# A change to a kernel

A Trainium2 kernel in raw Bass. Each change is traced through the code before it is run; then its result is given, and at the end why.

## The inputs

From the reference program:

~~~python
D_MODEL = 1024
BATCH = 1
SEQ = 512
DEPTH = 1
MIX_WIDTH = D_MODEL
GMLP_WIDTH = MIX_WIDTH // 2
RWKV_WIDTH = MIX_WIDTH - GMLP_WIDTH
HEAD_DIM = 64
GMLP_HEADS = GMLP_WIDTH // HEAD_DIM
RWKV_HEADS = RWKV_WIDTH // HEAD_DIM
CHUNK = 128
DECAY_LORA = 32
ICLR_LORA = 32
GATE_LORA = 96
RWKV_PROJ = 3 * RWKV_WIDTH + DECAY_LORA + ICLR_LORA + GATE_LORA
IN_WIDTH = 2 * GMLP_WIDTH + RWKV_PROJ
N_GROUPS = 4
EXPERTS_PER_GROUP = 8
N_EXPERTS = N_GROUPS * EXPERTS_PER_GROUP
TOP_K = 2
EXPERT_HIDDEN = 512
MOE_BLOCK = 128
RMS_EPS = 1e-6
LN_EPS = 1e-5
GN_EPS = 64e-5
DEPTH_2 = 2
PLE_DIM = 256
N_EVEN = (DEPTH_2 + 1) // 2
N_ODD = DEPTH_2 // 2
SSD_HEADS = 16
SSD_HEAD_DIM = 64
SSD_INNER = SSD_HEADS * SSD_HEAD_DIM
SSD_GROUPS = 2
SSD_HPG = SSD_HEADS // SSD_GROUPS
SSD_STATE = 128
SSD_CONV = 4
SSD_CHUNK = 128
SSD_XBC = SSD_INNER + 2 * SSD_GROUPS * SSD_STATE
SC_DIM = 1024
SC_CONV = 3
MIX_IN = SSD_INNER + SSD_XBC + SSD_HEADS + 3 * SC_DIM
MIX_OUT = SSD_INNER + SC_DIM
def setup_inputs(seed=0):
    out = dict(first_inputs(seed))
    for name, value in second_inputs(seed + 1).items():
        if name != "x":
            out[name + "_2"] = value
    return out
def setup_inputs(seed=0):
    import zlib
    import numpy as np
    out = dict(_drawn_inputs(seed))
    spreads = {}
    factors = {'ada_b': 4.974,
     'norm1_g': 3.462,
     'gmlp_ln_w': 7.621,
     'gmlp_ln_b': 29.05,
     'gmlp_bs': 3.46,
     'rwkv_w2': 6.962,
     'rwkv_a0': 2.727,
     'rwkv_k_k': 26.138,
     'rwkv_k_a': 5.449,
     'rwkv_gn_w': 27.071,
     'rwkv_gn_b': 46.335,
     'norm2_g': 3.524,
     'router_group_b': 8.0,
     'router_expert_b': 22.628,
     'ssd_conv_b_2': 8.0,
     'ssd_d_2': 4.399,
     'ssd_norm_w_2': 29.595,
     'b_qkv_2': 8.0,
     'attn_sinks_2': 8.0,
     'b_o_2': 5.052,
     'b_ple_gate_2': 8.0}
    for name, (base, spread) in spreads.items():
        noise = np.random.default_rng([zlib.crc32(name.encode()), seed]).standard_normal(out[name].shape)
        drawn = base * np.exp(spread * noise) if base else spread * noise
        out[name] = jnp.asarray(drawn.astype(out[name].dtype))
    for name, factor in factors.items():
        out[name] = (out[name] * factor).astype(out[name].dtype)
    return out
~~~

## The kernel

This version passes the check below. Parts that the changes do not touch are left out, as marked.

~~~python
from contextlib import ExitStack
import numpy as np
import concourse.bass as bass
from concourse import mybir
ALU = mybir.AluOpType
ACT = mybir.ActivationFunctionType
AX = mybir.AxisListType
F32 = mybir.dt.float32
I32 = mybir.dt.int32
F32R = mybir.dt.float32r
P = 128
SEQ = 512
D = 1024
KT = D // P
NCH = SEQ // P
HD = 64
LEVELS = 7
RAW = 4
RING = 8
UNIT = 2048
# ... lines 21 to 29 left out
FT = FF // P
# ... lines 31 to 44 left out
def every(v):
    v = np.asarray(v).reshape(-1)
    return np.broadcast_to(v, (P, v.size))
# ... lines 48 to 88 left out
def gm2(a):
    out = np.zeros((P, 4, 512), np.float32)
    bs = np.asarray(a["gmlp_bs"][0])
    for j in range(4):
        for o in range(2):
# ... lines 94 to 99 stand in the diff
    out = np.empty((N_EXP, 6, P, UNIT), np.float32)
    for n, key in enumerate(("moe_w_gate", "moe_w_up", "moe_w_down")):
# ... lines 102 to 109 left out
    def mat(group, key, layer, columns, k0=0, nk=KT):
# ... lines 111 to 164 left out
PLAN, N_FIRST = dense_plan()
MOE_UNITS = 6 * N_EXP
SPLIT_UNITS = [i for i, p in enumerate(PLAN) if p[0][0] not in ("ada",)]
SPLIT_NO = {i: n for n, i in enumerate(SPLIT_UNITS)}
UNITS_OF = {}
for _i, (_g, _nk, _nc, _) in enumerate(PLAN):
    UNITS_OF.setdefault(_g, []).append((_i, _nk, _nc))
# ... lines 172 to 177 stand in the diff
    a += [("ks", j) for j in range(4)] + [("bon", j) for j in range(4)] + [("lp", n) for n in range(4)]
    def four(name, d):
        return [(name, d, q) for q in range(4)]
    def two(name, d, lv):
# ... lines 182 to 195 stand in the diff
    a += [("bct", c) for c in range(4)] + [("xst", c, h) for c in range(4) for h in range(2)]
    a += [("cb", g) for g in range(2)]
# ... lines 198 to 206 left out
        for which in ("mix", "ffn"):
            a += [("lnm", which, layer), ("lnv", which, layer), ("lnb", which, layer)]
    return a
AUX = aux_plan()
# ... lines 211 to 217 stand in the diff
            a += [(n, k) for n in ("q", "oa") for k in range(KT)]
        a += [(("gu", layer), k) for k in range(KT)] + [(("hid", layer), j) for j in range(FT)]
# ... lines 220 to 231 left out
        self.eng, self.sem, self.n = eng, sem, 0
# ... lines 233 to 236 left out
def last_unit(group):
    return UNITS_OF[group][-1][0]
def build(nc, x_t, params, w_dense, p_t, w_moe, out_t, stop=None):
    ctx = ExitStack()
    with ctx:
        at_byte = [SBUF_AT]
        def sb(name, cols_):
            at = at_byte[0]
            at_byte[0] += -(-cols_ * 4 // 32) * 32
            return nc.alloc_sbuf_tensor_at(name, [P, cols_], F32, offset=at)
        sem = Named(nc, ctx)
        ring = sb("ring", RING * UNIT)
        ring_r = nc.alloc_sbuf_tensor_at("ring_r", [P, 4 * UNIT], F32R, offset=SBUF_AT + RAW * UNIT * 4)
        par = sb("par", N_PAR)
        masks = sb("masks", 12 * P)
# ... lines 252 to 257 left out
        psD = ctx.enter_context(nc.psum_tensor("psD", [P, 2, 2, 512], F32))
        psA = ctx.enter_context(nc.psum_tensor("psA", [P, 4, 512], F32))
        ident, ones, blk = (masks[:, P * i:P * i + P] for i in range(3))
# ... lines 261 to 264 left out
        def pc(name, j=None, n=1):
            lo, w = PCOL[name]
            return par[:, lo:lo + w] if j is None else par[:, lo + j:lo + j + n]
        def flat(lo, n):
            return arena[:, lo:lo + n]
        def area(lo, tiles):
            return arena[:, lo:lo + tiles * SEQ].rearrange("p (k t) -> p k t", k=tiles)
        X, H, SQA, YC = area(0, 8), area(4096, 8), area(8192, 8), area(22528, 8)
        XF, SQAF = flat(0, 4096), flat(8192, 4096)
        o = 12288
        A, C, E, KK, R, K, V = (area(4096 + 2048 * i, 4) for i in range(7))
        AF, CF, EF, KKF, RF, KF, VF = (flat(4096 + 2048 * i, 2048) for i in range(7))
# ... lines 277 to 290 stand in the diff
        AR = flat(10240, 4096).rearrange("p (a j c t) -> p j c a t", a=2, j=4, c=4)
        def ring_of(u, nk, nco):
            lo = (u % RAW) * UNIT
            return ring[:, lo:lo + nk * nco].rearrange("p (k n) -> p k n", k=nk)
        def bank(name):
            return psA[:, AUX_NO[name] % 4, :]
        def dbank(group):
            return psD[:, GROUP_NO[group] % 2, :, :]
        def ready(eng, name):
            eng.wait_ge(sem("aux_ready"), AUX_NO[name] + 1)
        def freed(name):
            return sem(f"aux_free{AUX_NO[name] % 4}")
        def group_ready(eng, group):
            eng.wait_ge(sem("units_done"), last_unit(("zv",) if group[0] == "zv" else group) + 1)
        def group_freed(group):
            return sem(f"pair_free{GROUP_NO[group] % 2}")
# ... lines 307 to 317 left out
        def parts(hi, lo, tiles):
            return area_r(hi, tiles), area_r(lo, tiles)
# ... lines 320 to 330 left out
        def part_ready(eng, name, k):
            eng.wait_ge(sem("x_lo"), PART_NO[(name, k)] + 1)
        def part_hi_ready(eng, name, k):
            eng.wait_ge(sem("x_hi"), PART_NO[(name, k)] + 1)
        g1_at, g2_at = ((RAW + 2 * (SPLIT_NO[last_unit(g)] % 2)) * UNIT for g in (("zu", 1), ("zu", 0)))
        G1, G2 = ring[:, g1_at:g1_at + UNIT], ring[:, g2_at:g2_at + UNIT].rearrange("p (k n) -> p k n", k=4)
# ... lines 337 to 339 left out
        MODC = psD[:, 1, 1, 0:16]
        LM = {5: CF[:, 0:1024], 6: flat(19456, 1024)}
        UI = CF[:, 1024:2048]
        LOW, INV, STEP = CF[:, 0:1024], CF[:, 1024:2048], flat(sp + 2048, 256)
# ... lines 344 to 365 stand in the diff
            return psA[:, at:at + 2, :]
# ... lines 367 to 384 left out
        at = [0]
# ... lines 386 to 431 left out
        PARTS = 3
# ... lines 433 to 462 left out
            sp_.wait_ge(sem("units_done"), N_FIRST)
# ... lines 464 to 604 left out
            act.wait_ge(sem("units_done"), N_FIRST)
# ... lines 606 to 884 left out
                pe.wait_ge(sem(f"pair_free{n}"), sum(1 for g in GROUPS[:GROUP_NO[("w_out", 3)] + 1]
                                                     if GROUP_NO[g] % 2 == n))
# ... lines 887 to 990 left out
        DT = [flat(21504 + 512 * i, 512) for i in range(8)]
# ... lines 992 to 1024 left out
        ATS = flat(26880, 64 * 8)
# ... lines 1026 to 1407 left out
                   .then_inc(sem("x_lo"), 1)
# ... lines 1409 to 1456 left out
                                                 ALU.add, ALU.subtract).then_inc(sem("x_lo"), 1)
# ... lines 1458 to 1500 left out
                                          ALU.subtract).then_inc(sem("x_lo"), 1)
# ... lines 1502 to 1584 left out
        def second_tensor(pe, aux, filled, dense, colsum, weights, product, tile_of, spread_stat):
# ... lines 1586 to 1687 left out
                    pe.nop().then_inc(sem("units_done"), 1)
# ... lines 1689 to 1708 left out
            for layer in range(2):
# ... lines 1710 to 1723 left out
                    mm.then_inc(sem("units_done"), 1)
# ... lines 1725 to 1763 left out
                for half in range(2):
                    for j in GATE_TILES[half]:
                        dense(("gu", layer, j), xr, at=("gu", layer) if j == 0 else None)
                    for j in range(4):
                        dense(("down", layer, half, j),
                              lambda k: (HID_P[0][:, k % HS, :], HID_P[1][:, k % HS, :]),
                              at=("hid", layer) if j == 0 else None, order=lambda k, half=half: FT // 2 * half + k)
# ... lines 1771 to 1782 left out
        def _(sp_):
# ... lines 1784 to 1786 left out
            def load(i):
                _, nk, nco, _ = PLAN[i]
# ... lines 1789 to 1792 left out
                        sp_.wait_ge(sem("units_done"), i - RAW + 1)
# ... lines 1794 to 1796 left out
            for i in range(N_FIRST):
# ... lines 1798 to 1801 left out
                if i == last_unit(("zu", 1)) + RAW:
                    for n, h in ((1, 0), (0, 1)):
                        at = g1_at if n == 0 else g2_at
                        sp_.wait_ge(sem("units_done"), last_unit(("zu", h)) + 1)
# ... lines 1806 to 1816 left out
        def _(pool):
            step = Steps(pool, sem("pool_step"))
# ... lines 1819 to 1847 left out
            def heads_map(dst):
                for c in range(NCH):
                    rows_ = slice(32 * c, 32 * c + 32)
                    step(pool.tensor_copy(dst[rows_].rearrange("p (h d) -> p h d", h=8),
                                          ident[rows_, 32 * c:32 * c + 8].unsqueeze(2).to_broadcast([32, 8, HD])))
            heads_map(HEADS)
            pool.nop().then_inc(sem("consts"), 1)
            pool.wait_ge(sem("ar"), 4)
            step(pool.memset(INV, 0.0))
# ... lines 1857 to 1863 stand in the diff
                               pattern=[[0, 8], [1, P]], channel_multiplier=-1).then_inc(sem("ws_causal"), 1)
            for d in range(1, NCH):
                ready(pool, ("u", d - 1, 6, 1))
                for p0, p1, t0, t1 in FILLED_XI:
                    step(pool.memset(XI[p0:p1].rearrange("p (h t) -> p h t", h=8)[:, :, t0:t1], 0.0))
                if d >= 2:
                    chain_ready(pool, "sa", d - 2)
# ... lines 1871 to 1879 stand in the diff
            if stop == 2:
# ... lines 1881 to 1883 left out
        def _(act):
            step = Steps(act, sem("act_step"))
            roots = [0]
            def root(ap):
                roots[0] += 1
                act.wait_ge(sem("root_in"), roots[0])
                act.activation(ap, ap, ACT.Sqrt).then_inc(sem("root_out"), 1)
            def cut(n):
                u = SPLIT_UNITS[n]
                _, nk, nco, _ = PLAN[u]
                loaded(act, u)
                if n >= 2:
                    act.wait_ge(sem("units_done"), SPLIT_UNITS[n - 2] + 1)
                act.activation(parts_of(u, nk, nco)[0], ring_of(u, nk, nco), ACT.Copy).then_inc(sem("w_hi"), 1)
            ahead = Ahead(cut)
            ahead.limit = last_unit(("zu", 1))
            def x_hi(dst, src, **kw):
                act.activation(dst, src, ACT.Identity if kw else ACT.Copy, **kw).then_inc(sem("x_hi"), 1)
            act.wait_ge(sem("x_in"), 16)
            act.activation(SQAF, XF, ACT.Square).then_inc(sem("sq1"), 1)
            act.wait_ge(sem("par_in"), 32)
            def mod_row(c, j, at, dst):
                n_ = ("mr", c, j)
                ready(act, n_)
                act.activation(dst[:, 256 * at:256 * at + 256], bank(n_)[:, 0:256], ACT.Copy)\
                   .then_inc(freed(n_), 1)
# ... lines 1910 to 1914 left out
            for k in range(KT):
                act.wait_ge(sem("gains"), 2)
                act.activation(H[:, k, :], H[:, k, :], ACT.Identity, scale=gain[:, k:k + 1],
                               bias=mod[:, k:k + 1]).then_inc(sem("h1"), 1)
                act.wait_ge(sem("h1"), k + 1)
# ... lines 1920 to 1939 left out
            act.activation(EF, KKF, ACT.Square).then_inc(sem("kk_sq"), 1)
            lora(("lora_wa",), 64, 0, 12)
            act.wait_ge(sem("shift_b"), 5)
            act.activation(LO[0:32, 0, :], LO[0:32, 0, :], ACT.Tanh).then_inc(sem("lora_act"), 1)
            halves("r", 0, R, 0)
            root(NORM)
            for j in range(4):
                ready(act, ("wl", j))
                act.activation(C[:, j, :], bank(("wl", j)), ACT.Sigmoid, bias=pc("w0", j))\
                   .then_inc(freed(("wl", j)), 1)
                ready(act, ("al", j))
                act.activation(A[:, j, :], bank(("al", j)), ACT.Sigmoid, bias=pc("a0", j))\
                   .then_inc(freed(("al", j)), 1)
# ... lines 1953 to 1960 left out
            halves("v", 0, V, 8)
            halves("v", 1, V, 8)
# ... lines 1963 to 1968 stand in the diff
                act.activation(VTOK[:, 2 * h:2 * h + 2, :], dbank(("zv", h)), ACT.Gelu_apprx_tanh)\
                   .then_inc(group_freed(("zv", h)), 1)
            ahead.leave(("zv", 1))
            root(small[:, 48:52])
# ... lines 1973 to 1976 left out
            def diagonals(d):
                act.wait_ge(sem("consts"), d + 3)
# ... lines 1979 to 1982 left out
            def by_tokens(d):
                for nm, buf in (("vt", VTK), ("bt", BTK), ("kt", KTK)):
                    ready(act, (nm, d))
                    if d > 0:
                        chain_ready(act, "st", d - 1)
                    act.activation(buf, bank((nm, d)), ACT.Copy).then_inc(freed((nm, d)), 1)
            def halfway(d, lv):
                for q in range(2):
# ... lines 1991 to 1996 stand in the diff
            for d in range(NCH + 1):
                if d < NCH:
# ... lines 1999 to 2007 stand in the diff
                if d == 0:
                    mod_row(1, 0, 0, MROW)
                halfway(d, 5)
# ... lines 2011 to 2016 stand in the diff
                halfway(d, 6)
# ... lines 2018 to 2032 stand in the diff
            moe_act(act, step, root, ahead, x_hi)
            if stop == 2:
                return
            second_act(act, step, root, ahead, x_hi)
        @block.vector
        def _(dve):
# ... lines 2039 to 2045 left out
            def ask_root():
                asked[0] += 1
                dve.nop().then_inc(sem("root_in"), 1)
                return asked[0]
            def inverse(count, ap):
                dve.wait_ge(sem("root_out"), count)
                step(dve.reciprocal(ap, ap))
            def take(name, ins):
                ins.then_inc(freed(name), 1)
                dve.wait_ge(freed(name), AUX_NO[name] // 4 + 1)
# ... lines 2056 to 2060 left out
            def cut(n):
                u = SPLIT_UNITS[n]
                _, nk, nco, _ = PLAN[u]
                hi, lo_ = parts_of(u, nk, nco)
                dve.wait_ge(sem("w_hi"), n + 1)
                dve.tensor_tensor(lo_, ring_of(u, nk, nco), hi, ALU.subtract).then_inc(sem("w_lo"), 1)
            ahead = Ahead(cut)
            ahead.limit = last_unit(("zu", 1))
            def x_lo(name, k, both, src):
                part_hi_ready(dve, name, k)
                dve.tensor_tensor(both[1][:, k, :], src, both[0][:, k, :], ALU.subtract).then_inc(sem("x_lo"), 1)
# ... lines 2072 to 2079 left out
            for k in range(KT):
                ins = dve.tensor_tensor(H[:, k, :], X[:, k, :], small[:, :], ALU.mult)
# ... lines 2082 to 2112 left out
            def by_chunk():
                inverse(ask_root(), NORM)
                step(dve.tensor_tensor(NORM_C.rearrange("p (c t) -> p c t", c=NCH),
                                       NORM.unsqueeze(1).to_broadcast([P, NCH, P]),
                                       PICK[:, 0:NCH].unsqueeze(2).to_broadcast([P, NCH, P]), ALU.mult))
                dve.nop().then_inc(sem("norm"), 1)
# ... lines 2119 to 2185 left out
            for b in range(4):
                rows_ = slice(32 * b, 32 * b + 32)
                step(dve.transpose(low[rows_], small_blocks[rows_, b % 2]))
            for n in range(4):
                dve.nop().then_inc(freed(("lp", n)), 1)
            dve.wait_ge(sem("consts"), 2)
# ... lines 2192 to 2202 left out
            dve.transpose(INV_T.rearrange("p (k i) -> p i k", i=32), inv).then_inc(sem("lm"), 1)
            dve.wait_ge(sem("lm"), 1)
            st6, agg = small[:, 0:24], small[:, 32:40]
            for h in range(2):
                dve.wait_ge(group_freed(("zv", h)), GROUP_NO[("zv", h)] // 2 + 1)
# ... lines 2208 to 2219 left out
            def mixed(k):
                n_ = ("gm", k)
                if k == 0:
                    dve.wait_ge(sem("gm2_in"), 16)
                    for h in range(2):
                        dve.wait_ge(group_freed(("zu", h)), GROUP_NO[("zu", h)] // 2 + 1)
                ready(dve, n_)
                bs = G2[:, 0, :].rearrange("p (j t) -> p j t", j=4)
# ... lines 2228 to 2234 stand in the diff
                n_ = ("mo", c, i)
                ready(dve, n_)
                lo = 16 + 8 * c + 4 * i
                dve.tensor_tensor(mod[:, lo:lo + 4], bank(n_)[:, 0:4], pc("ada_b", lo, 4), ALU.add)\
                   .then_inc(freed(n_), 1)
            def diagonals(d):
                dve.wait_ge(sem("consts"), d + 3)
                for b in range(4):
                    step(dve.transpose(diagonal(XI, b), inverse_of(d, b)))
            def masked(nm, d, q, ops):
# ... lines 2245 to 2248 left out
                for i in range(2):
                    dve.nop().then_inc(freed((nm, d, q + i)), 1)
            def both(m):
# ... lines 2252 to 2284 left out
            def level_6(d):
                for q in range(2):
# ... lines 2287 to 2289 left out
                    take(n_, dve.tensor_tensor(XTS[d % 2][:, qs], XTS[d % 2][:, qs], bank(n_), ALU.add))
                    dve.nop().then_inc(sem("x_new"), 1)
            def new_state(c):
# ... lines 2293 to 2300 stand in the diff
                if c > 0:
# ... lines 2302 to 2343 stand in the diff
                for b in range(2):
                    j = 2 * h + b
                    dve.scalar_tensor_tensor(X[:, j, :], dbank(("w_out", h))[:, b, :], mod[:, 16 + j:17 + j],
                                             X[:, j, :], ALU.mult, ALU.add).then_inc(sem("x_mixed"), 1)
                dve.wait_ge(sem("x_mixed"), 2 * h + 2)
                dve.nop().then_inc(group_freed(("w_out", h)), 1)
# ... lines 2350 to 2357 left out
        def _(pe):
            done_aux = [0]
            def aux(name):
                n = done_aux[0]
                assert AUX[n] == name, (AUX[n], name)
                done_aux[0] += 1
                if n >= 4:
                    pe.wait_ge(sem(f"aux_free{n % 4}"), n // 4)
                return psA[:, n % 4, :]
            def filled(mm):
                mm.then_inc(sem("aux_ready"), 1)
            def weights(u, nk, nco):
                pe.wait_ge(sem("w_lo"), SPLIT_NO[u] + 1)
                return parts_of(u, nk, nco)
            def product(out, w, x, start, stop_):
                for i, (a, b) in enumerate(((1, 0), (0, 1), (0, 0))):
                    mm = pe.matmul(out, w[a], x[b], start=start and i == 0, stop=stop_ and i == 2)
                return mm
# ... lines 2376 to 2379 left out
            def dense(group, rhs, widths=(P, P), at=None, order=lambda k: k, part=None):
                n = GROUP_NO[group]
                if n >= 2 and part != 1:
                    pe.wait_ge(sem(f"pair_free{n % 2}"), n // 2)
                if part != 1:
                    keep_clock(psD[:, n % 2, 0, :], WARM.get(at, 0))
                units = UNITS_OF[group]
                k0, total = 0, sum(nk for _, nk, _ in units)
                for i, (u, nk, nco) in enumerate(units):
                    if part is not None and i != part:
                        k0 += nk
                        continue
                    w = weights(u, nk, nco)
                    offs = [sum(widths[:b]) for b in range(len(widths))]
                    def column(b, k):
                        off, width = offs[b], widths[b]
                        return product(psD[0:width, n % 2, b, :], [v[:, k, off:off + width] for v in w],
                                       rhs(order(k0 + k)), k0 + k == 0, k0 + k == total - 1)
                    if at is not None:
                        for k in range(nk):
                            part_ready(pe, at, order(k0 + k))
                            for b in range(len(widths)):
                                mm = column(b, k)
                    else:
                        for b in range(len(widths)):
                            for k in range(nk):
                                mm = column(b, k)
                    mm.then_inc(sem("units_done"), 1)
                    k0 += nk
            def tile_of(both):
                return lambda k: (both[0][:, k, :], both[1][:, k, :])
# ... lines 2411 to 2424 left out
            def modulation(c, j, unit):
                out = aux(("mr", c, j))
                u, nk, nco = UNITS_OF[("ada", unit)][0]
                loaded(pe, u)
                w = ring_of(u, nk, nco)
                at = PCOL["c"][0]
# ... lines 2431 to 2433 left out
                mm.then_inc(sem("units_done"), 1)
# ... lines 2435 to 2441 left out
            pe.wait_ge(sem("consts"), 1)
# ... lines 2443 to 2460 left out
            def by_head(name, src, signal):
                out = aux(name)
                for j in range(4):
                    pe.wait_ge(sem(signal), j + 1 if signal == "gn_sq" else 1)
                    for c in range(NCH):
                        mm = pe.matmul(out[32 * c:32 * c + 32, 0:P], PICK[:, 32 - 2 * j:64 - 2 * j],
                                       src[:, j, P * c:P * c + P], start=(j == 0), stop=(j == 3))
                filled(mm)
            def to_heads(name, heads, count):
                pe.wait_ge(sem("norm"), count)
                for j in range(4):
                    filled(pe.matmul(aux((name, j)), heads[:, P * j:P * j + P], NORM_C, start=True, stop=True))
# ... lines 2473 to 2477 left out
            pe.wait_ge(sem("lora_act"), 1)
# ... lines 2479 to 2493 left out
            for o_ in range(2):
                hp = slice(HD * o_, HD * o_ + HD)
                for half in range(2):
                    n = 2 * (1 - o_) + half
                    for c in (2 * half, 2 * half + 1):
                        for j in range(4):
                            for g in range(2):
                                rows_, at_ = slice(HD * g, HD * g + HD), P * c + HD * g
# ... lines 2502 to 2505 left out
            for i, (u, nk, nco) in enumerate(UNITS_OF[("zv",)]):
                w = weights(u, nk, nco)
                for b in range(2):
                    if i == 0:
                        pe.wait_ge(group_freed(("zv", b)), GROUP_NO[("zv", b)] // 2)
# ... lines 2511 to 2515 left out
                mm.then_inc(sem("units_done"), 1)
            dense(("zu", 0), hr)
            dense(("zu", 1), hr)
            g2, ws = G2, G1[:, 0:1024].rearrange("p (h t) -> p h t", h=8)
            def mix_tokens(k):
                out = aux(("gm", k))
                pe.wait_ge(sem("ws_causal"), 1)
                for h in range(8):
                    mm = pe.matmul(out[HD * (h % 2):HD * (h % 2) + HD, P * (h // 2):P * (h // 2) + P],
                                   VTOK[:, k, HD * h:HD * h + HD], ws[:, h, :], start=True, stop=True)
                filled(mm)
# ... lines 2527 to 2538 left out
            def products(nm, src, d):
                tk = slice(P * d, P * d + P)
                for q in (0, 2):
                    outs = [aux((nm, d, q + o_)) for o_ in range(2)]
                    for i in range(2):
                        j = q + i
                        for o_ in range(2):
# ... lines 2546 to 2548 left out
                            if i == 1:
                                filled(mm)
            def u0(c):
                VT_, AK_ = ("vt", c), ("ak", c, 3)
                pe.wait_ge(freed(VT_), AUX_NO[VT_] // 4 + 1)
# ... lines 2554 to 2560 stand in the diff
                        pe.matmul(out[:, P * j:P * j + P], AR[:, j, c, 0, :], ST[:, P * j:P * j + P],
                                  start=True, stop=False, skip_group_check=True)
                    mm = pe.matmul(out[:, HD * h:HD * h + HD], AKS[c % 2][:, h, 0, :], VTK[:, HD * h:HD * h + HD],
                                   start=(c == 0), stop=(c == 0 or h % 2 == 1), skip_group_check=(c > 0))
                mm.then_inc(sem("chain"), 1)
# ... lines 2566 to 2572 stand in the diff
                mm.then_inc(sem("chain"), 1)
            def y(c):
# ... lines 2575 to 2581 stand in the diff
                    if c > 0:
                        pe.matmul(o_, ST[:, HD * h:HD * h + HD], AR[:, j, c, 1, :], start=True, stop=False)
                    pe.matmul(o_, SAS[:, HD * h:HD * h + HD], ABS[c % 2][:, h, :], start=(c == 0), stop=False)
# ... lines 2585 to 2591 stand in the diff
                    mm = pe.matmul(out[:, ts_], KTK[:, ts_], VTK[:, ts_], start=False, stop=True)
                mm.then_inc(sem("chain"), 1)
# ... lines 2594 to 2604 left out
            def whole(lv, d):
                if lv == 5:
                    pe.wait_ge(sem("xt_in"), d + 1)
                for q in range(2):
                    n_, old = ("u", d, lv, q), ("xt", d, 5, q)
                    out = aux(("xt", d, lv, q))
                    pe.wait_ge(freed(n_), AUX_NO[n_] // 4 + 1)
                    if lv == 6:
                        pe.wait_ge(freed(old), AUX_NO[old] // 4 + 1)
                    for i in range(4):
# ... lines 2615 to 2625 stand in the diff
            to_column(("mo", 0, 0), MROW, 4, ("mr", 1, 1))
            half(6, 0)
# ... lines 2628 to 2631 left out
            for h in range(2):
                pe.wait_ge(group_freed(("zu", h)), GROUP_NO[("zu", h)] // 2 + 1)
            for d in range(1, NCH):
# ... lines 2635 to 2670 stand in the diff
            if stop == 2:
                return
            second_tensor(pe, aux, filled, dense, colsum, weights, product, tile_of, spread)
STOP = None
def kernel(**inputs):
# ... lines 2676 to 2678 left out
    dense = np.zeros((len(PLAN) + 2, P, UNIT), np.float32)
    dense[-2], dense[-1] = gm1(a), gm2(a)
    for i, (_, nk, nco, fill) in enumerate(PLAN):
# ... lines 2682 to 2697 left out
~~~

## The check

Each version is built for the chip and then run in the instruction-level simulator with its race detector on. The run must end, and the outputs must be finite and agree with the reference within bounds. A version can fail by a data race, a semaphore race, a deadlock, NaN or inf, wrong values, a read of memory that it has not written, or a refusal by the build. The simulator fills memory that was never written with NaN and refuses most reads of bytes that still belong to an earlier tile.

## Change 1, to the kernel above

~~~diff
--- before.py
+++ after.py
@@ -94,6 +94,7 @@
             out[64 * o:64 * o + 64, 0, P * j:P * j + P] = bs[2 * j + o]
     out[0:32, 1] = np.asarray(a["rwkv_w2"][0])
     out[32:64, 1] = np.asarray(a["rwkv_a2"][0])
+    out[:, 2] = every(a["rwkv_gn_w"][0])
     out[0:96, 3] = np.asarray(a["rwkv_g2"][0])
     return out.reshape(P, UNIT)
 def moe_units(a):
@@ -172,6 +173,7 @@
 GROUPS = [q for g in dict.fromkeys(p[0] for p in PLAN) if g[0] != "ada"
           for q in ([(*g, h) for h in range({"zv": 2, "ple_w": 4}[g[0]])] if g[0] in ("zv", "ple_w") else [g])]
 GROUP_NO = {g: i for i, g in enumerate(GROUPS)}
+MIX_ORDER = (0, 3, 1, 2)
 def aux_plan():
     a = [("mr", 0, 0), ("mr", 0, 1), ("ss", 1)] + [("mr", 0, j) for j in range(2, 8)] + [("kn",)]
     a += [(n, j) for j in range(4) for n in ("wl", "al")]
@@ -182,14 +184,16 @@
         return [(name, d, lv, q) for q in range(2)]
     def tokens(d):
         return [(n, d) for n in ("vt", "bt", "kt")]
-    a += tokens(0) + [("mr", 1, 0)] + four("ab", 0) + four("ak", 0) + [("gm", 0)]
+    a += tokens(0) + [("mr", 1, 0)] + four("ab", 0) + four("ak", 0) + [("gm", MIX_ORDER[0])]
     a += two("u", 0, 5) + [("mr", 1, 1)] + two("xt", 0, 5) + [("mo", 0, 0)]
     a += two("u", 0, 6) + [("mr", 1, 2)] + two("xt", 0, 6) + [("mr", 1, 3), ("mo", 0, 1)]
     for d in range(1, NCH):
-        a += four("ab", d) + four("ak", d) + [("gm", d)] + tokens(d)
-        a += two("u", d, 5) + [("mr", d + 1, 0), ("mr", d + 1, 1)] + two("xt", d, 5) + [("mo", d, 0), ("mr", d + 1, 2)]
-        a += two("u", d, 6) + [("mr", d + 1, 3)] + two("xt", d, 6) + [("mo", d, 1)]
-    a += [("gnm", j) for j in range(4)] + [("gnv",)] + [("gns", j) for j in range(4)] + [("gg", j) for j in range(4)]
+        late = [("gns", d - 2), ("gg", d - 2)] if d > 1 else []
+        a += four("ab", d) + late + four("ak", d) + [("gm", MIX_ORDER[d])] + tokens(d)
+        a += two("u", d, 5) + [("mr", d + 1, 0), ("mr", d + 1, 1), ("gnm", d - 1)] + two("xt", d, 5)
+        a += [("mo", d, 0), ("mr", d + 1, 2), ("gnv", d - 1)] + two("u", d, 6) + [("mr", d + 1, 3)]
+        a += two("xt", d, 6) + [("mo", d, 1)]
+    a += [("gns", 2), ("gg", 2), ("gnm", 3), ("gnv", 3), ("gns", 3), ("gg", 3)]
     a += [("ss", 2), ("sb", 2), ("lg",), ("lt",)] + [("ht", m, h) for m in range(4) for h in range(2)] + [("rank",), ("idx",)]
     a += [("comb", k) for k in range(4)]
     a += [("da_t",), ("last",)]
@@ -211,7 +215,8 @@
 AUX_NO = {name: i for i, name in enumerate(AUX)}
 assert len(AUX_NO) == len(AUX)
 def act_split_plan():
-    a = [(n, k) for n in ("h1", "yc", "x0", "z") for k in range(KT)]
+    a = [("h1", k) for k in range(KT)] + [("yc", k) for k in range(3)]
+    a += [(n, k) for n in ("x0", "z") for k in range(KT)]
     a += [("ys", k) for k in range(8, 16)] + [("ys", k) for k in range(8)]
     for layer in range(2):
         if layer == 1:
@@ -277,14 +282,15 @@
         LO = area(o + 14336, 3)
         sp = o + 14336 + 1536
         BTK, KTK, VTK, UU, SAS = (flat(sp + 512 * i, 512) for i in range(5))
-        ST, T2 = flat(sp + 2560, 512), flat(sp + 3072, 512)
+        ST = flat(sp + 2560, 512)
         VTOK = area(sp + 2816, 4)
         T1, RK_T = flat(sp, 512), area(sp + 2816, 4)
         WA2 = flat(sp + 2048, 512)
         NORM, NORM_C = flat(32512, P), flat(sp + 2560, 512)
         LN_W, LN_B = flat(sp, 512), flat(sp + 512, 512)
         HEADS = LO[:, 1, :]
-        HEADS2 = flat(31744, 512)
+        HEADS2, NORM2 = masks[:, 5 * P:9 * P], masks[:, 9 * P:10 * P]
+        GATE2 = flat(32512, 512)
         PICK = flat(33536, 64)
         small = flat(sp + 4864, 512)
         stat = small[:, 0:4]
@@ -344,22 +350,27 @@
         INV_T = flat(o + 14336, 1024)
         MROW0, MROW = flat(sp, 2048), small
         H_P = parts(o + 3 * 2048, o + 5 * 2048, 8)
-        YC_P = parts(o, 4096, 8)
+        CONV_P, GN_P = parts(14336, 4096, 4), parts(6144, 10240, 4)
         XI = flat(24576, 1024)
-        XTS = [flat(25600, 1024), ring[:, g1_at + UNIT:g1_at + UNIT + 1024]]
+        XTS = [ring[:, g1_at + UNIT:g1_at + UNIT + 1024], flat(25600, 1024)]
         ABS = [t.rearrange("p (h t) -> p h t", h=8)
-               for t in (flat(18432, 1024), ring[:, g1_at + UNIT + 1024:g1_at + 2 * UNIT])]
+               for t in (ring[:, g1_at + UNIT + 1024:g1_at + 2 * UNIT], flat(18432, 1024))]
         AKS = [t.rearrange("p (h a t) -> p h a t", h=8, a=2)
-               for t in (flat(20480, 2048), ring[:, g2_at + UNIT:g2_at + 2 * UNIT])]
+               for t in (ring[:, g2_at + UNIT:g2_at + 2 * UNIT], flat(20480, 2048))]
         MIXED = masks[:, 5 * P:9 * P].rearrange("p (j t) -> p j t", j=4)
         CHAIN = ("u0", "sa", "y", "st")
-        def chain_at(name):
-            i = CHAIN.index(name)
+        def chain_at(name, c):
+            i = {"u0": 2, "sa": 3, "y": 2}[name] if c == NCH - 1 else CHAIN.index(name)
             return psD[:, i // 2, i % 2, :]
+        def chunk(t, c):
+            return t[:, :, P * c:P * c + P]
+        GN_SQ = INV_T.rearrange("p (o c t) -> p o c t", o=2, c=4)[:, :, 0:2]
         def chain_ready(eng, name, c):
             eng.wait_ge(sem("chain"), 4 * c + CHAIN.index(name) + 1)
         def chain_freed(eng, name, c):
             eng.wait_ge(sem("chain_free"), 3 * c + CHAIN.index(name) + 1)
+        def chunk_norm(c):
+            return NORM2[32 * c:32 * c + 32]
         def two_banks(name):
             at = AUX_NO[name] % 4
             assert at % 2 == 0
@@ -1857,7 +1868,7 @@
             pool.memset(INV[:, 0:1024:33], 1.0).then_inc(sem("consts"), 1)
             group_ready(pool, ("zu", 1))
             step(pool.memset(flat(24576, 2048), 0.0))
-            pool.memset(XTS[1], 0.0).then_inc(sem("consts"), 1)
+            pool.memset(XTS[0], 0.0).then_inc(sem("consts"), 1)
             pool.wait_ge(sem("gm1_in"), 16)
             ws = G1[:, 0:1024].rearrange("p (h t) -> p h t", h=8)
             pool.affine_select(out=ws, in_=ws, compare_op=ALU.is_ge, fill=0.0, base=0,
@@ -1871,9 +1882,12 @@
                     for p0, p1, t0, t1 in FILLED_XT:
                         step(pool.memset(XTS[d % 2][p0:p1].rearrange("p (h t) -> p h t", h=8)[:, :, t0:t1], 0.0))
                 pool.nop().then_inc(sem("consts"), 1)
-            ready(pool, ("gm", 3))
-            heads_map(HEADS2)
-            pool.nop().then_inc(sem("ws_causal"), 1)
+                if d == 1:
+                    pool.wait_ge(sem("gm2_in"), 16)
+                    pool.wait_ge(freed(("mo", 0, 0)), AUX_NO[("mo", 0, 0)] // 4 + 1)
+                    heads_map(HEADS2)
+                    step(pool.tensor_tensor(HEADS2, HEADS2, G2[:, 2, :], ALU.mult))
+                    pool.nop().then_inc(sem("ws_causal"), 1)
             if stop == 1:
                 return
             moe_pool(pool, step)
@@ -1963,6 +1977,8 @@
             lora(("lora_g",), 96, 2, 13)
             act.wait_ge(sem("shift_b"), 14)
             act.activation(LO[0:96, 2, :], LO[0:96, 2, :], ACT.Sigmoid).then_inc(sem("lora_act"), 1)
+            for j in range(4):
+                act.activation(E[:, j, :], E[:, j, :], ACT.Identity, bias=pc("gn_b", j)).then_inc(sem("lora_act"), 1)
             ahead.enter(("zv", 0))
             for h in range(2):
                 group_ready(act, ("zv", h))
@@ -1991,6 +2007,10 @@
                     ready(act, ("u", d, lv, q))
                     act.activation(UI[:, 512 * q:512 * q + 512], bank(("u", d, lv, q)), ACT.Copy)\
                        .then_inc(freed(("u", d, lv, q)), 1)
+            def squares(c):
+                act.wait_ge(sem("gn_c"), c + 1)
+                act.activation(GN_SQ, chunk(V, c).rearrange("p (o c) t -> p o c t", o=2), ACT.Square)\
+                   .then_inc(sem("gn_sq"), 1)
             def chain_copy(name, c, dst, src):
                 chain_ready(act, name, c)
                 act.activation(dst, src, ACT.Copy).then_inc(sem("chain_free"), 1)
@@ -1999,9 +2019,11 @@
                     diagonals(d)
                 if d > 0:
                     c = d - 1
-                    chain_copy("u0", c, UU, chain_at("u0"))
-                    chain_copy("sa", c, SAS, chain_at("sa"))
-                    chain_copy("y", c, V[:, :, P * c:P * c + P], chain_at("y").rearrange("p (j t) -> p j t", j=4))
+                    chain_copy("u0", c, UU, chain_at("u0", c))
+                    chain_copy("sa", c, SAS, chain_at("sa", c))
+                    if d == NCH:
+                        ahead(last_unit(("w_out", 1)))
+                    chain_copy("y", c, chunk(V, c), chain_at("y", c).rearrange("p (j t) -> p j t", j=4))
                 if d == NCH:
                     break
                 by_tokens(d)
@@ -2011,6 +2033,14 @@
                 if d > 0:
                     mod_row(d + 1, 0, 0, MROW)
                 mod_row(d + 1, 1, 1, MROW)
+                if d == 1:
+                    act.wait_ge(sem("gm2_in"), 16)
+                    act.activation(GATE2[0:96], G2[0:96, 3, :], ACT.Copy).then_inc(sem("lora_act"), 1)
+                if d == NCH - 1:
+                    act.wait_ge(sem("y_halves"), 1)
+                    x_hi(CONV_P[0], YC[:, 0:4, :])
+                if d > 0:
+                    squares(d - 1)
                 ready(act, ("mo", d, 0))
                 if d > 0:
                     mod_row(d + 1, 2, 0, MROW)
@@ -2018,15 +2048,18 @@
                 if d == 0:
                     mod_row(1, 2, 0, MROW)
                 mod_row(d + 1, 3, 1, MROW)
-            for j in range(4):
-                act.wait_ge(sem("gn_c"), j + 1)
-                act.activation(C[:, j, :], A[:, j, :], ACT.Square).then_inc(sem("gn_sq"), 1)
-            root(NORM)
+                if d == NCH - 1:
+                    act.wait_ge(sem("ws_causal"), 2)
+                    ahead.limit = N_FIRST - 1
+                    ahead(last_unit(("w_out", 0)))
+                if d > 0:
+                    root(chunk_norm(d - 1))
             act.wait_ge(sem("y_halves"), 2)
-            ahead.limit = N_FIRST - 1
-            ahead(last_unit(("w_out", 0)))
-            for k in range(KT):
-                x_hi(YC_P[0][:, k, :], YC[:, k, :])
+            x_hi(GN_P[0][:, :, 0:384], V[:, :, 0:384])
+            squares(NCH - 1)
+            root(chunk_norm(NCH - 1))
+            act.wait_ge(sem("y_halves"), 3)
+            x_hi(GN_P[0][:, :, 384:512], V[:, :, 384:512])
             ahead(N_FIRST - 1)
             if stop == 1:
                 return
@@ -2228,7 +2261,7 @@
                 t1 = MIXED
                 take(n_, dve.tensor_tensor(t1, bank(n_).rearrange("p (j t) -> p j t", j=4), bs, ALU.add))
                 step(dve.tensor_tensor(YC[:, 0:4, P * k:P * k + P], YC[:, 0:4, P * k:P * k + P], t1, ALU.mult))
-                if k == 3:
+                if k == MIX_ORDER[3]:
                     dve.nop().then_inc(sem("y_halves"), 1)
             lmv = {lv: t.rearrange("p (h t) -> p h t", h=8) for lv, t in LM.items()}
             def columns(c, i):
@@ -2293,8 +2326,8 @@
                 chain_ready(dve, "st", c)
                 fac = gain[:, 32:48].rearrange("p (j c) -> p j c", c=4)[:, :, c:c + 1].to_broadcast([P, 4, P])
                 stv = ST.rearrange("p (j v) -> p j v", j=4)
-                t1v = T2[:, :].rearrange("p (j v) -> p j v", j=4)
-                psv = chain_at("st").rearrange("p (j v) -> p j v", j=4)
+                t1v = chunk(A, 0)
+                psv = chain_at("st", c).rearrange("p (j v) -> p j v", j=4)
                 blkb = blk.unsqueeze(1).to_broadcast([P, 4, P])
                 dve.wait_ge(sem("chunk_gain"), 1)
                 step(dve.tensor_tensor(t1v, psv, blkb, ALU.mult))
@@ -2302,42 +2335,65 @@
                     step(dve.tensor_tensor(t1v, t1v, stv, ALU.add))
                 step(dve.tensor_tensor(stv, t1v, fac, ALU.mult))
                 dve.nop().then_inc(sem("state"), 1)
+            def centred(c):
+                n_ = ("gnm", c)
+                ready(dve, n_)
+                take(n_, dve.scalar_tensor_tensor(chunk(V, c), bank(n_).rearrange("p (j t) -> p j t", j=4), -1.0 / HD,
+                                                  chunk(V, c), ALU.mult, ALU.add))
+                dve.nop().then_inc(sem("gn_c"), 1)
+            def variance(c):
+                n_ = ("gnv", c)
+                rows_ = slice(32 * c, 32 * c + 32)
+                ready(dve, n_)
+                take(n_, dve.tensor_scalar(chunk_norm(c), bank(n_)[rows_, 0:P], 1.0 / HD, 64e-5, ALU.mult, ALU.add))
+                return ask_root()
+            def scales(c, asked_at):
+                inverse(asked_at, chunk_norm(c))
+                dve.nop().then_inc(sem("norm"), 1)
+            def normed(c):
+                n_, g_ = ("gns", c), ("gg", c)
+                v = chunk(V, c)
+                ready(dve, n_)
+                take(n_, dve.tensor_tensor(v, v, bank(n_).rearrange("p (j t) -> p j t", j=4), ALU.mult))
+                if c == 0:
+                    dve.wait_ge(sem("lora_act"), 6)
+                step(dve.tensor_tensor(v, v, chunk(E, c), ALU.add))
+                ready(dve, g_)
+                take(g_, dve.tensor_tensor(v, v, bank(g_).rearrange("p (j t) -> p j t", j=4), ALU.mult))
+                if c >= 2:
+                    dve.nop().then_inc(sem("y_halves"), 1)
+            def yc_lo(k, dst, src, hi):
+                part_hi_ready(dve, "yc", k)
+                dve.tensor_tensor(dst, src, hi, ALU.subtract).then_inc(sem("x_lo"), 1)
             for d in range(NCH):
                 diagonals(d)
                 ab_masks(d)
+                if d > 1:
+                    normed(d - 2)
                 ak_masks(d)
-                mixed(d)
+                mixed(MIX_ORDER[d])
                 if d > 0:
                     new_state(d - 1)
+                    centred(d - 1)
+                if d == NCH - 1:
+                    yc_lo(0, CONV_P[1], YC[:, 0:4, :], CONV_P[0])
                 level_5(d)
                 columns(d, 0)
+                if d > 0:
+                    asked_at = variance(d - 1)
                 level_6(d)
                 columns(d, 1)
-            chain_freed(dve, "y", NCH - 1)
-            for j in range(4):
-                n_ = ("gnm", j)
-                ready(dve, n_)
-                take(n_, dve.scalar_tensor_tensor(A[:, j, :], bank(n_), -1.0 / HD, V[:, j, :], ALU.mult, ALU.add))
-                dve.nop().then_inc(sem("gn_c"), 1)
-            ready(dve, ("gnv",))
-            take(("gnv",), dve.tensor_scalar(NORM, bank(("gnv",))[:, 0:P], 1.0 / HD, 64e-5, ALU.mult, ALU.add))
-            by_chunk()
-            for j in range(4):
-                n_ = ("gns", j)
-                ready(dve, n_)
-                take(n_, dve.scalar_tensor_tensor(A[:, j, :], A[:, j, :], pc("gn_w", j), bank(n_),
-                                                  ALU.mult, ALU.mult))
-                step(dve.scalar_tensor_tensor(YC[:, 4 + j, :], A[:, j, :], pc("gn_b", j), E[:, j, :],
-                                              ALU.add, ALU.add))
-            for j in range(4):
-                n_ = ("gg", j)
-                ready(dve, n_)
-                take(n_, dve.tensor_tensor(YC[:, 4 + j, :], YC[:, 4 + j, :], bank(n_), ALU.mult))
-            dve.nop().then_inc(sem("y_halves"), 1)
+                if d > 0:
+                    scales(d - 1, asked_at)
             ahead.limit = N_FIRST - 1
             ahead(last_unit(("w_out", 0)))
-            for k in range(KT):
-                x_lo("yc", k, YC_P, YC[:, k, :])
+            normed(2)
+            ahead(last_unit(("w_out", 1)))
+            yc_lo(1, GN_P[1][:, :, 0:384], V[:, :, 0:384], GN_P[0][:, :, 0:384])
+            centred(3)
+            scales(3, variance(3))
+            normed(3)
+            yc_lo(2, GN_P[1][:, :, 384:512], V[:, :, 384:512], GN_P[0][:, :, 384:512])
             for h in range(4):
                 ahead.enter(("w_out", h))
                 group_ready(dve, ("w_out", h))
@@ -2554,7 +2610,7 @@
                 pe.wait_ge(freed(AK_), AUX_NO[AK_] // 4 + 1)
                 if c > 0:
                     pe.wait_ge(sem("state"), c)
-                out = chain_at("u0")
+                out = chain_at("u0", c)
                 for h in range(8):
                     j = h // 2
                     if c > 0 and h % 2 == 0:
@@ -2566,7 +2622,7 @@
             def sa(c):
                 chain_freed(pe, "u0", c)
                 pe.wait_ge(sem("x_new"), 4 * c + 4)
-                out = chain_at("sa")
+                out = chain_at("sa", c)
                 for h in range(8):
                     mm = pe.matmul(out[:, HD * h:HD * h + HD], hs(XTS[c % 2], h), UU[:, HD * h:HD * h + HD],
                                    start=True, stop=True)
@@ -2575,7 +2631,7 @@
                 chain_freed(pe, "sa", c)
                 if c > 0:
                     chain_freed(pe, "y", c - 1)
-                out = chain_at("y")
+                out = chain_at("y", c)
                 for h in range(8):
                     j, hp = h // 2, slice(HD * (h % 2), HD * (h % 2) + HD)
                     o_ = out[hp, P * j:P * j + P]
@@ -2585,7 +2641,7 @@
                     mm = pe.matmul(o_, VTK[:, HD * h:HD * h + HD], AKS[c % 2][:, h, 1, :], start=False, stop=True)
                 mm.then_inc(sem("chain"), 1)
             def st(c):
-                out = chain_at("st")
+                out = chain_at("st", c)
                 for j in range(4):
                     ts_ = slice(P * j, P * j + P)
                     pe.matmul(out[:, ts_], BTK[:, ts_], SAS[:, ts_], start=True, stop=False)
@@ -2615,11 +2671,50 @@
                         mm = pe.matmul(out[:, P * i:P * i + P], hs(UI, 4 * q + i), hs(XTS[d % 2], 4 * q + i),
                                        start=True, stop=True)
                     filled(mm)
+            def group_mean(c):
+                chain_freed(pe, "y", c)
+                filled(pe.matmul(aux(("gnm", c)), blk, chunk(V, c), start=True, stop=True))
+            def group_squares(c):
+                pe.wait_ge(sem("gn_sq"), c + 1)
+                out = aux(("gnv", c))
+                for j in range(4):
+                    mm = pe.matmul(out[32 * c:32 * c + 32, 0:P], PICK[:, 32 - 2 * j:64 - 2 * j],
+                                   GN_SQ[:, j // 2, j % 2, :], start=(j == 0), stop=(j == 3))
+                filled(mm)
+            def group_scales(c):
+                rows_ = slice(32 * c, 32 * c + 32)
+                pe.wait_ge(sem("ws_causal"), 2)
+                pe.wait_ge(sem("norm"), c + 2)
+                out = aux(("gns", c))
+                for j in range(4):
+                    mm = pe.matmul(out[:, P * j:P * j + P], HEADS2[rows_, P * j:P * j + P], chunk_norm(c),
+                                   start=True, stop=True)
+                filled(mm)
+                pe.wait_ge(sem("lora_act"), 7)
+                out = aux(("gg", c))
+                for j in range(4):
+                    mm = pe.matmul(out[:, P * j:P * j + P], GATE2[0:96, P * j:P * j + P], LO[0:96, 2, P * c:P * c + P],
+                                   start=True, stop=True)
+                filled(mm)
+            def w_out(h, k0, k1):
+                n = GROUP_NO[("w_out", h)]
+                u, nk, nco = UNITS_OF[("w_out", h)][0]
+                if k0 == 0:
+                    pe.wait_ge(sem(f"pair_free{n % 2}"), n // 2)
+                w = weights(u, nk, nco)
+                part_ready(pe, "yc", 0 if k1 <= 4 else 2)
+                for b in range(2):
+                    for k in range(k0, k1):
+                        both = CONV_P if k < 4 else GN_P
+                        mm = product(psD[:, n % 2, b, :], [v[:, k, P * b:P * b + P] for v in w],
+                                     [v[:, k % 4, :] for v in both], k == 0, k == KT - 1)
+                if k1 == KT:
+                    mm.then_inc(sem("units_done"), 1)
             by_tokens(0)
             modulation(1, 0, 8)
             products("ab", A, 0)
             products("ak", K, 0)
-            mix_tokens(0)
+            mix_tokens(MIX_ORDER[0])
             half(5, 0)
             modulation(1, 1, 9)
             whole(5, 0)
@@ -2635,36 +2730,41 @@
                 products("ab", A, d)
                 u0(d - 1)
                 sa(d - 1)
+                if d > 1:
+                    group_scales(d - 2)
                 products("ak", K, d)
                 y(d - 1)
-                mix_tokens(d)
+                mix_tokens(MIX_ORDER[d])
                 st(d - 1)
                 by_tokens(d)
                 half(5, d)
                 modulation(d + 1, 0, 8 + 4 * d)
                 modulation(d + 1, 1, 9 + 4 * d)
+                group_mean(d - 1)
                 whole(5, d)
                 to_column(("mo", d, 0), MROW, 4, ("mr", d + 1, 1))
                 modulation(d + 1, 2, 10 + 4 * d)
+                group_squares(d - 1)
                 half(6, d)
                 modulation(d + 1, 3, 11 + 4 * d)
                 whole(6, d)
                 to_column(("mo", d, 1), MROW, 4, ("mr", d + 1, 3))
+            chain_freed(pe, "y", NCH - 2)
             u0(NCH - 1)
             sa(NCH - 1)
+            group_scales(2)
+            w_out(0, 0, 2)
             y(NCH - 1)
-            chain_freed(pe, "y", NCH - 1)
-            for j in range(4):
-                filled(pe.matmul(aux(("gnm", j)), blk, V[:, j, :], start=True, stop=True))
-            by_head(("gnv",), C, "gn_sq")
-            pe.wait_ge(sem("ws_causal"), 2)
-            to_heads("gns", HEADS2, 2)
-            pe.wait_ge(sem("lora_act"), 2)
-            for j in range(4):
-                mm = pe.matmul(aux(("gg", j)), g2[0:96, 3, P * j:P * j + P], LO[0:96, 2, :], start=True, stop=True)
-                filled(mm)
-            for h in range(4):
-                dense(("w_out", h), tile_of(YC_P), at="yc" if h == 0 else None)
+            w_out(0, 2, 4)
+            group_mean(3)
+            w_out(1, 0, 2)
+            group_squares(3)
+            w_out(1, 2, 4)
+            group_scales(3)
+            for h in range(2):
+                w_out(h, 4, KT)
+            for h in range(2, 4):
+                w_out(h, 0, KT)
             if stop == 1:
                 return
             moe_tensor(pe, aux, filled, dense, colsum, product, keep_clock, spread)
~~~

### Trace

1. Hunks in order.
- `gm2`: slot 2 of `G2` gets `rwkv_gn_w`.
- `MIX_ORDER = (0, 3, 1, 2)`, and the aux order: `gnm`, `gnv`, `gns`, `gg` become per chunk, four names of each as before except `gnv`, which goes from one to four.
- `act_split_plan`: three `yc` parts instead of eight.
- Buffers: `T2` is dropped. `HEADS2, NORM2 = masks[:, 5 * P:9 * P], masks[:, 9 * P:10 * P]`. `GATE2 = flat(32512, 512)`. The parities of `XTS`, `ABS` and `AKS` are swapped. New `CONV_P`, `GN_P`, `GN_SQ`. `chain_at(name, c)` moves banks for c = 3.
- Pool: the memset goes to `XTS[0]`. `heads_map(HEADS2)` and a multiply move to d = 1.
- ACT: `gn_b` bias on `E`, copy of `GATE2`, `squares`, per-chunk `root`, new `x_hi` calls.
- DVE: `t1v = chunk(A, 0)`, `centred`, `variance`, `scales`, `normed`, `yc_lo`.
- PE: `group_mean`, `group_squares`, `group_scales`, `w_out`, and the new tail.

2. Arena map. A is 4096-6144, C 6144-8192, E 8192-10240, AR 10240-14336, K 14336-16384, V 16384-18432. `UI` is 7168-8192. sp = 28160. ST is 30720-31232, VTOK 30976-33024 (512 per k), `small` 33024. Does ST hit a live VTOK tile? It overlaps tile 0 only, and `mix_tokens(0)` ran at d = 0, before `new_state(0)` at d = 1. The old T2 (31232-31744) would hit tile 1, now read at d = 2, and its replacement `chunk(A, 0)` was last read at d = 0. Closed.

3. `GATE2` equals VTOK tile 3. That tile is read by `mix_tokens(3)` at d = 1. ACT writes GATE2 after `mod_row(2, 1, 1, MROW)`, which waits for aux `("mr", 2, 1)`, filled by PE after `("gm", 3)`. The Trainium skill states that matmuls complete in program order, so the wait covers the read. The reader waits `lora_act` 7: 1 tanh, 1 sigmoid, 4 `gn_b`, 1 copy make 7. DVE waits 6 for E. Both counts match.

4. `GN_SQ` takes columns 0-255 and 512-767 of `INV_T`. Does it destroy inverses still needed? `inverse_of` is left out, so its columns are not visible. `squares(0)` waits `gn_c` 1, which DVE raises after `diagonals(1)`; an (o, c, t) layout would make chunks 0 and 1 dead by then. The overwrite of squares c by c+1 waits for `centred(c+1)`, hence for `gnm` c+1, which PE fills after `group_squares(c)`. Ordered.

5. Split buffers. `CONV_P[0]` is K. It is written by ACT at d = 3 after `by_tokens(3)` and a later `mr`, so PE's K reads are over. `CONV_P[1]` is A, written after `new_state(2)` and after the high part. `GN_P[1]` (10240-12288) for columns 0:384 shares only chunks 0-2 with AR a = 0, while `u0(3)` reads chunk 3: disjoint bytes. `GN_P[0]` covers LM5 and UI. It waits `y_halves` 2, raised by `mixed(2)` and `normed(2)`; the latter follows `gns` 2, which PE fills after `whole(6, 3)`. Closed.

6. Chain banks for c = 3: `u0` and `y` use index 2 (`psD[:, 1, 0]`), `sa` index 3, leaving `psD[:, 0]` for `w_out(0)`. `y(3)` overwrites `u0(3)`'s bank after `chain_freed(pe, "sa", 3)`, and `u0(3)` overwrites `y(2)`'s bank after `chain_freed(pe, "y", NCH - 2)`. `w_out(1)` uses `psD[:, 1]` after `group_mean(3)`, which waits for the `y` copy, assuming w_out 0 has even group number. The printed lines do not settle that number, and the step is left there.

7. Aux parity. `two_banks` asserts `at % 2 == 0`. The first 30 names precede `tokens(0)`, and d = 1 starts at 56. The two names `late` keep `ab` and `ak` even. `("xt", 1, 5, 0)` moves from 72 to 73. Whether `level_5` calls `two_banks` on `xt` is in left-out lines, so nothing is concluded.

8. `HEADS2` = `masks[:, 5 * P:9 * P]`. Who else touches columns 640-1152 of masks? An unchanged context line in the next hunk says `MIXED = masks[:, 5 * P:9 * P].rearrange("p (j t) -> p j t", j=4)`. In `mixed(k)`, `t1 = MIXED` is written by `take(n_, dve.tensor_tensor(t1, bank(n_)..., bs, ALU.add))` and read back in the multiply into YC. DVE calls `mixed(MIX_ORDER[d])` at d = 0, 1, 2 and 3. Previously HEADS2 was at 31744 and did not share these bytes.

9. Is there an order at d = 1? Pool waits `gm2_in` 16 and `freed(("mo", 0, 0))`. DVE frees `("mo", 0, 0)` in `columns(0, 0)`, after `mixed(0)`, so only the first use of MIXED is ordered before the pool writes. Pool then runs `heads_map(HEADS2)` and the multiply, and raises `ws_causal` to 2. The `consts` increment for d = 1 comes before these writes, so `diagonals(1)` on DVE does not cover them. `mixed(3)` waits `ready(("gm", 3))`, and PE's `mix_tokens` waits only `ws_causal` 1. The first waits for 2 are ACT's at d = 3 and PE's in `group_scales(0)` at d = 2. No printed wait orders Pool's HEADS2 writes and DVE's MIXED write and read in d = 1.

10. What about values, supposing a lucky order? `mixed(1)` at d = 2 comes after `normed(0)` has consumed `gns` 0, and overwrites all of HEADS2. PE's `group_scales(1)` at d = 3 then reads token-mix results as head weights. Pool never rebuilds HEADS2, so chunks 1, 2 and 3 are scaled by wrong numbers on every schedule.

11. NORM2 (1152-1280) is outside MIXED. Chunk rows 32c are matched with HEADS2 rows 32c. `norm` counts c + 2 follow the single increment from the early `by_chunk`. These hold.

12. Ranking. The first fault is the unordered Pool write against the DVE write and read of masks 640-1152 at chunk 1. It is met before the certain corruption of later chunks can reach an output. A build refusal through bank parity stays possible but rests on unseen lines. The forecast is a data race, with wrong values as what would follow without a detector.

Verdict before the run: it fails with a data race (chance of passing: 4 in 100).

### Result

The version failed with a data race.

~~~text
RaceCondition: Single-core race (core 0)
WRITE(masks_52) without proper synchronization with prior op WRITE(masks_52) which is Pool instruction #48, but this WRITE is only synchronized with Pool instructions through #43.
Prior Instruction I-1254 :  PL TensorTensor wait:S[pool_step]>=39 out=[dt.float32@masks_52_set+640:[[1536, 128], [1, 512]]] in=[dt.float32@masks_52_set+640:[[1536, 128], [1, 512]], dt.float32@ring_49_set+9216:[[16384, 128], [1, 512]]] op=AluOpType.mult  update:S[pool_step]++1
Current Instruction I-5164 : DVE TensorTensor wait:S[aux_ready]>=65 out=[dt.float32@masks_52_set+640:[[1536, 128], [1, 512]]] in=[dt.float32@psA_set:[[2048, 128], [1, 512]], dt.float32@ring_49_set+8192:[[16384, 128], [1, 512]]] op=AluOpType.add  update:S[aux_free0]++1
~~~

## Trying a fix

Steps 8 and 9 found it: I-1254 is Pool's multiply into `HEADS2` at masks column 640, I-5164 DVE's `t1 = MIXED` write for `("gm", 3)`, aux number 64, hence `aux_ready` 65. Step 10's overwrite shows that a wait alone cannot cure it; the scratch needs other bytes.

~~~diff
--- before.py
+++ after.py
@@ -2259,5 +2259,5 @@
                 ready(dve, n_)
                 bs = G2[:, 0, :].rearrange("p (j t) -> p j t", j=4)
-                t1 = MIXED
+                t1 = chunk(A, 0)
                 take(n_, dve.tensor_tensor(t1, bank(n_).rearrange("p (j t) -> p j t", j=4), bs, ALU.add))
                 step(dve.tensor_tensor(YC[:, 0:4, P * k:P * k + P], YC[:, 0:4, P * k:P * k + P], t1, ALU.mult))
~~~

`chunk(A, 0)` has the same 4 by 128 shape. `gm` 0 follows PE's `products("ab", A, 0)`, so its bytes are dead by `mixed(0)`; `new_state` uses them later on the same engine, and `CONV_P[1]` is written after the last `mixed`. `HEADS2` then survives to chunk 3, with no extra space. The message came from the run, so the build passed. Left-out readers of A or masks, and later tail faults, remain possible. Chance of passing: 74 in 100.

The patched version failed with a data race.

~~~text
RaceCondition: Single-core race (core 0)
WRITE(arena_56) without proper synchronization with prior op READ(rounded10240_4_62) which is PE instruction #1569, but this WRITE is only synchronized with PE instructions through #1555.
Prior Instruction I-10458 :  PE Matmult out=[dt.float32@psD_set+1024:[[2048, 128], [1, 512]]] in=[dt.float32r@rounded10240_4_62_set:[[2048, 128], [1, 512]], dt.float32r@ring_r_50_set+5120:[[8192, 128], [1, 128]]] start_tensor_calc=False stop_tensor_calc=False tile_size=(128, 128) tile_position=(0, 0) 
Current Instruction I-2092 : ACT Activation wait:S[x_mixed]>=5 out=[dt.float32@arena_56_set+10240:[[33600, 128], [1, 512]]] in=[dt.float32@arena_56_set+2048:[[33600, 128], [1, 512]], 0, 1, 0] func=ActivationFunctionType.Square  update:S[sq2]++1
~~~

### A second try, on top of the first

The `HEADS2` race is gone; a second fault that it hid now shows. PE I-10458 reads `rounded10240_4`, the low half of `GN_P`, for a product into `psD` at +1024. ACT I-2092 squares arena +2048, which is `X` tile 4, into +10240, which is `SQA` tile 4 (8192 + 4 * 512), after `x_mixed` 5. DVE raises that count in `("w_out", 2)`, while `("w_out", 3)` still has to read `GN_P`. ACT knows PE only through #1555; the read is #1569. The change set this off with `parts(6144, 10240, 4)`: the old `YC_P` lay at 12288-16384 and 4096-8192, clear of `SQA` at 8192-12288. The low half needs 2048 columns there that are already dead. The `AR` half a = 1 at 12288 serves, and keeps squares and `w_out` overlapped, which a wait would not.

~~~diff
--- before.py
+++ after.py
@@ -351,5 +351,5 @@
         MROW0, MROW = flat(sp, 2048), small
         H_P = parts(o + 3 * 2048, o + 5 * 2048, 8)
-        CONV_P, GN_P = parts(14336, 4096, 4), parts(6144, 10240, 4)
+        CONV_P, GN_P = parts(14336, 4096, 4), parts(6144, 12288, 4)
         XI = flat(24576, 1024)
         XTS = [ring[:, g1_at + UNIT:g1_at + UNIT + 1024], flat(25600, 1024)]
~~~

The four split buffers now cover exactly the bytes of the old `YC_P`, so later writers meet the old limits. Columns 0:384 of each tile hold `AR` chunks 0-2 of a = 1, last read by `y(2)`; `y(3)` reads chunk 3. Columns 384:512 are written after `normed(3)`, hence after `y(3)`. No wait or count changes. Left-out writers near `V` or the masks, whose lifetimes the change lengthened, remain the risk. Chance of passing: 82 in 100.

The patched version passed the check.

The pass bears out both diagnoses: `mixed` off the `HEADS2` columns and `GN_P[1]` off the `SQA` tiles. The patch cures both faults by disjoint bytes; it adds no wait and gives up no overlap. That no left-out line uses these bytes of A and `AR` at those times was assumed, and only the run supports it. The patched version was not run on a chip.

## Why change 1 failed

The rule comes from the two messages: accesses of the same bytes by different engines, at least one of them a write, need an order made by a wait or a chain of waits. It holds for two writes, as on `masks`, and for a write after a read, as on the arena.

Before the change, `HEADS2` lay at `flat(31744, 512)`, apart from `MIXED`, and was built after `ready(pool, ("gm", 3))`. The old `YC_P` lay clear of `SQA`, so ACT's squares needed no wait on the `w_out` products that were still reading split halves. Waiting for an `X` tile orders ACT after DVE's write of that tile, not after the products of a later `w_out` group.

Neither race was run on a chip. The Trainium skill, in "Trainium Architecture — The Big Picture", calls unsynchronised concurrent access to the same memory a real hazard. In the first fault, even in a lucky order, `mixed(1)` overwrites `HEADS2` before `group_scales(1)` reads it. In the second, nothing keeps ACT's square from landing in `GN_P[1]` before `("w_out", 3)` has read it.

The trace in hindsight. The forecast was right. Steps 8 and 9 decided it and hold; the count in the first message agrees with step 7's start of 56.

Step 10's overwrite of `HEADS2` for chunks 1 to 3 follows from the code but was not run. The patched version does not have it, since `mixed` no longer writes there.

Step 5 was wrong to close the split buffers. It compared `GN_P[1]` at 10240 only with `AR`, and those bytes also lie in `SQA` (8192 to 12287). The second run failed there, and the patched version moved the buffer. Step 12 therefore missed a second race behind the first.

Steps 4, 6 and 7 rested on left-out lines: `inverse_of`, the group number of `w_out` 0, and the users of `two_banks`. The first message came from a run, so the build had gone through and step 7's assert had not fired. The second message settles the number in step 6: the read that ACT's wait does not cover belongs to `("w_out", 3)`, and its product goes to `psD[:, 1]`, so `w_out` 0 has an even group number. The pass makes a fault from steps 4 and 6 unlikely in the simulator.

To carry over. When a buffer moves onto bytes that another name still aliases, list every later use of every name on those bytes, in later phases too. Check that each new writer's wait covers the last earlier use, and that nothing overwrites the new contents before their last read.
